# A change to a kernel

A Trainium2 kernel in raw Bass. Each change is traced through the code before it is run; then its result is given, and at the end why.

## The inputs

From the reference program:

~~~python
D_MODEL = 1024
BATCH = 1
SEQ = 512
DEPTH = 1
CHUNK = 64
POOL_WIDTH = D_MODEL // 2
POOL_GROUPS = 4
POOL_GROUP_DIM = POOL_WIDTH // POOL_GROUPS
POOL_WINDOWS = (2, 4, 8, 16)
CONV_WIDTH = D_MODEL // 2
CONV_K = 31
D_FF = 4 * D_MODEL
IN_COLS = POOL_WIDTH + 2 * CONV_WIDTH + 2 * D_MODEL
EPS = 1e-6
NSA_HEADS = 8
NSA_KV_GROUPS = 2
NSA_HPG = NSA_HEADS // NSA_KV_GROUPS
NSA_HEAD_DIM = 64
N_NSA_BRANCH = 3
CMP_LEN = 32
CMP_STRIDE = 16
CMP_HIDDEN = 128
SLC_LEN = 64
SLC_TOPK = 16
WINDOW = 512
Q_BLOCK = 128
FORCE_SCORE = 1.0e4
GLA_HEADS = 4
GLA_DK = 64
GLA_DV = 128
GLA_GATE_RANK = 16
GLA_GATE_TAU = 16.0
GLA_CHUNK = 64
ROPE_THETA = 500000.0
ROPE_DIM = NSA_HEAD_DIM // 4
D_FF_2 = (8 * D_MODEL + 3 * 256 - 1) // (3 * 256) * 256
NEG_INF = -1e30
NSA_Q_COLS = NSA_HEADS * NSA_HEAD_DIM
NSA_KV_COLS = N_NSA_BRANCH * 2 * NSA_KV_GROUPS * NSA_HEAD_DIM
NSA_GATE_COLS = NSA_HEADS * N_NSA_BRANCH
GLA_QK_COLS = GLA_HEADS * GLA_DK
GLA_V_COLS = GLA_HEADS * GLA_DV
def setup_inputs(seed=0):
    out = dict(first_inputs(seed))
    for name, value in second_inputs(seed + 1).items():
        if name != "x":
            out[name + "_2"] = value
    return out
def setup_inputs(seed=0):
    import zlib
    import numpy as np
    out = dict(_drawn_inputs(seed))
    spreads = {}
    factors = {'conv_b': 2.851,
     'conv_ln_b': 5.95,
     'norm_mix_2': 6.48,
     'cmp_pe_k_2': 8.0,
     'cmp_pe_v_2': 38.038,
     'cmp_k_w1_2': 3.97,
     'cmp_k_w2_2': 4.038,
     'gla_gate_b_2': 5.708,
     'gla_norm_2': 8.0,
     'norm_ffn_2': 17.057}
    for name, (base, spread) in spreads.items():
        noise = np.random.default_rng([zlib.crc32(name.encode()), seed]).standard_normal(out[name].shape)
        drawn = base * np.exp(spread * noise) if base else spread * noise
        out[name] = jnp.asarray(drawn.astype(out[name].dtype))
    for name, factor in factors.items():
        out[name] = (out[name] * factor).astype(out[name].dtype)
    return out
~~~

## The kernel

This version passes the check below. Parts that the changes do not touch are left out, as marked.

~~~python
import itertools
import numpy as np
import concourse.bass as bass
from concourse import mybir
from contextlib import ExitStack
P = 128
T = 512
D = 1024
KT = D // P
TT = T // P
POOL_G = 4
CONV_K = 31
# ... lines 13 to 18 left out
GLA_H, GLA_DK, GLA_DV = 4, 64, 128
# ... lines 20 to 40 left out
    def wait(self, eng, back=0):
# ... lines 42 to 77 left out
def build(nc, a, out):
    f32, f32r, bf16 = mybir.dt.float32, mybir.dt.float32r, mybir.dt.bfloat16
    ALU, ACT, AX = mybir.AluOpType, mybir.ActivationFunctionType, mybir.AxisListType
    ADD, SUB, MUL, MAX = ALU.add, ALU.subtract, ALU.mult, ALU.max
    def at(name, shape, dt, kb):
        return nc.alloc_sbuf_tensor_at(name, [P] + shape, dt, offset=16512 + int(kb * KB))
    def f(ap):
        return ap.bitcast(f32)
# ... lines 86 to 142 left out
    def S(name):
        if name not in sems:
            sems[name] = ctx.enter_context(nc.semaphore(name))
        return sems[name]
# ... lines 147 to 163 left out
    N_SLABS = s_at
# ... lines 165 to 206 left out
    A = at("gla_attn", [GLA_H, T], f32, R1 + 16)
# ... lines 208 to 210 left out
    VG = at("v_gla", [TT, GLA_H, GLA_DV], f32, R1 + 40)
# ... lines 212 to 214 left out
    QL, KL = at("q_level", [2, T], f32, R1 + 55), at("k_level", [2, T], f32, R1 + 59)
    QLS, KLS = [at("q_level_even", [2, T], f32, R1), QL], [at("k_level_even", [2, T], f32, R1 + 4), KL]
# ... lines 217 to 221 left out
    ST = at("gla_state", [2, 3, GLA_DV], f32, R1 + 63)
# ... lines 223 to 245 left out
    AHI, ALO = at("ffn_in_hi", [8, 4, T // 2], f32r, R1), at("ffn_in_lo", [8, 4, T // 2], f32r, R1 + 32)
    ASUM = at("ffn_in_sums", [4, 4, T // 2], f32, R1 + 48)
# ... lines 248 to 270 left out
    SCORE = [M[0:2], G[2:4]]
# ... lines 272 to 278 left out
    SIDE = [slice(0, HALF), slice(HALF, T)]
    FFN_ROOT, FFN_RSTD = 5, 3
    SF, N_W = PH["fgate0"][0], 11
    W_SLAB = [PH[f"fgate{w}"][0] - SF for w in range(N_W)]
    W_OF = {W_SLAB[w]: w for w in range(1, N_W)}
    SPLIT_AT = [SF + sum(3 if x in W_OF else 1 for x in range(f_)) for f_ in range(N_SLABS - SF + 1)]
# ... lines 285 to 287 left out
    ORDER = (1, 6, 7, 5, 2, 3, 4)
    JOINS = 8
    U2_AT, U3_AT, U4_AT, C22_AT, C11_AT, C12_AT, C21_AT, SCALED_AT = range(1, 9)
    def done_at(w, p):
        return 7 * (w - 1) + ORDER.index(p) + 1
# ... lines 293 to 300 left out
        before = 16 * sum(PIECES[x] for x in RING_SLABS if x < SF and SLOT[x] == f_ % 3 - 1) if f_ % 3 else 32
# ... lines 302 to 306 left out
    def _(sp):
        for t in range(TT):
            sp.dma_start(XTOK[:, t, :], a["x"][0, t * P:(t + 1) * P, :]).then_inc(S(f"x_loaded{t}"), 16)
        def load(s, pieces):
# ... lines 311 to 319 left out
            if s in PREV:
                sp.wait_ge(S("lo_done"), PREV[s] + 1)
# ... lines 322 to 391 left out
        def ffn_load(f_, pieces):
            if f_ == 0:
                sp.wait_ge(S("block_full"), BLOCKS_BEFORE[PH["wout"][0]])
            elif f_ == 1:
                sp.wait_ge(S("lo_done"), PH["wout"][0] + 4)
# ... lines 397 to 402 left out
        def gate_up_load(w):
            for n, src in enumerate((w_g, w_u)):
                f_ = W_SLAB[w] + n
# ... lines 406 to 424 left out
    def _(pe):
# ... lines 426 to 436 left out
        def slab(s, hi, lo, kts=range(KT), ready=None):
            pe.wait_ge(S("lo_done"), s + 1)
# ... lines 439 to 444 left out
        def first_slab(s, blocks, hi_base, lo_base):
# ... lines 446 to 449 left out
            for w in (hi_of, lo_of):
                if w is lo_of:
                    pe.wait_ge(S("lo_done"), s + 1)
# ... lines 453 to 471 left out
        def mean_rows(src, start, stop, bank=M[0]):
# ... lines 473 to 508 left out
        pe.wait_ge(S("lo_done"), s + 1)
# ... lines 510 to 524 left out
        def half_depth(name, j, hi, lo, first=0, count=4):
            s0, _, b0, _ = PH[name]
            pe.wait_ge(S("lo_done"), s0 + j + 1)
# ... lines 528 to 572 left out
        def half_spread(half, bank):
            rows = slice(64 * half, 64 * half + 64)
# ... lines 575 to 578 left out
        pe.wait_ge(S("lo_done"), PH["wo"][0] + 4)
# ... lines 580 to 591 left out
        def first_up():
            s, m = PH["up0"][0], PH["up0"][2]
            pe.wait_ge(S("lo_done"), s + 2)
# ... lines 595 to 637 left out
        pe.wait_ge(S("lo_done"), PH["down3"][0] + 4)
# ... lines 639 to 660 left out
        def first_in():
            blocks = [(s0, 0, m0), (s0 + 1, 0, m0 + 1), (s0 + 1, P, m0 + 2)]
            pe.wait_ge(S("lo_done"), s0 + 2)
# ... lines 664 to 696 left out
        pe.wait_ge(S("lo_done"), s0 + 3)
# ... lines 698 to 704 left out
        for j in range(2):
            rows = slice(32 * j, 32 * j + 32)
# ... lines 707 to 723 left out
        def level(l):
# ... lines 725 to 730 left out
            for j in range(2):
                banks = take(2 * j), take(2 * j + 1)
                last = TT // 2 - 1 if l < LEVELS else TT - 1
                for c in range(last + 1):
                    cs = slice(c * P, (c + 1) * P)
                    for q in range(2):
                        rows = slice(GLA_DK * q, GLA_DK * q + GLA_DK)
                        keys = KG_TURNED[rows, j, c // 2, :] if l == LEVELS and c % 2 else kl[rows, j, cs]
                        mm = nc.tensor.matmul(banks[q][:, cs], keys, ql[rows, j, cs], start=True, stop=True)
                        if c == last:
                            mm.then_inc(S("level_full"), 1)
        def half(j, b, inside=None, at_kt=0):
            s = s0 + j
            m = BLOCKS_BEFORE[s] + b
            if b == 0:
                pe.wait_ge(S("lo_done"), s + 1)
            gemm(s, m, range(KT), P * b, h(HHI), h(HLO), lambda n: inside() if inside and n == at_kt else None)
        def v_branch(i):
            pe.wait_ge(*evac_at(BLOCKS_BEFORE[s0 + 7] + 3 + 2 * i))
            to_tokens(VS[i], take(0), "vb_T")
        def gate_block(x):
            half(12 + x // 2, x % 2)
        for k in range(8):
            if k in (4, 6):
                half(7 + k // 2, 0, lambda: v_branch(k // 2 - 2), 4)
            elif k < LEVELS:
                half(7 + k // 2, k % 2)
            if k < LEVELS:
                level(k)
        half(10, 1, lambda: level(LEVELS), 2)
        pe.wait_ge(S("kl_ready"), 2 * LEVELS + 2)
        for j in range(2):
            to_tokens(KL[:, j, :], take(j), "k_T")
        half(11, 0)
        misc[0].wait(pe)
        misc[1].wait(pe)
        for j in range(2):
            bank = take(2 + j)
            for c in range(3):
                for q in range(2):
                    hd = 2 * j + q
                    mm = nc.tensor.matmul(bank[q * 64:q * 64 + 64, c * P:(c + 1) * P], KTOK[:, c, hd * 64:hd * 64 + 64],
                                          VG[:, c, hd, :], start=True, stop=True)
            mm.then_inc(S("update_full"), 1)
        half(11, 1)
        misc[2].wait(pe)
        misc[3].wait(pe)
        pe.wait_ge(S("ql_ready"), 2 * LEVELS + 2)
        for j in range(2):
            banks = take(2 * j), take(2 * j + 1)
# ... lines 781 to 793 stand in the diff
            pe.wait_ge(S("gla_sq_ready"), hd + 1)
            bank = take(0) if hd == 0 else bank
            nc.tensor.matmul(bank[32 * hd:32 * hd + 32, :], INV[128][:, 0:32], SQH[hd], start=True, stop=True).then_inc(S("gla_mean"), 1)
        gate_block(2)
        pe.wait_ge(S("gla_rstd"), 1)
        for hd in range(GLA_H):
            nc.tensor.matmul(take((hd + 1) % 4)[:], ONE32[32 * hd:32 * hd + 32, :], RS4[32 * hd:32 * hd + 32, :],
                             start=True, stop=True).then_inc(S("gla_rstd_full"), 1)
        gate_block(3)
        pe.wait_ge(*evac_at(BLOCKS_BEFORE[s0 + 11] + 1))
        gate_block(4)
        pe.wait_ge(S("cmp_loaded"), 16 * 4)
        pe.wait_ge(S("gpsimd_step"), WINDOWS_DONE)
        bank = take(2)
        for j in range(16):
            for kv in range(2):
                mm = nc.tensor.matmul(bank[64 * kv:64 * kv + 64, 0:P], ZP[:, kv, j, :], W1[kv][:, j, :], start=j == 0, stop=j == 15)
        mm.then_inc(S("hidden_full"), 1)
        gate_block(5)
        def gate_part(x, first, last):
            s = s0 + 12 + x // 2
            m, b = BLOCKS_BEFORE[s] + x % 2, x % 2
            if first == 0:
                pe.wait_ge(S("lo_done"), s + 1)
                pe.wait_ge(evac[m % 4], m // 4 + 1)
            for n in range(first, last):
                w, y = ((hi_of, HHI), (hi_of, HLO), (lo_of, HHI))[n % 3]
                mm = nc.tensor.matmul(G[m % 4][:], w(s)[:, n // 3, P * b:P * b + P], y[:, n // 3, :], start=n == 0, stop=n == 23)
            if last == 24:
                mm.then_inc(S("block_full"), 1)
        misc[2].wait(pe)
        nc.tensor.transpose(take(3)[:, 0:P], HX[:], IDENT[:]).then_inc(S("hidden_T"), 1)
        gate_part(6, 0, 8)
        misc[3].wait(pe)
        bank = take(0)
        for g in range(2):
            mm = nc.tensor.matmul(bank[64 * g:64 * g + 64, 0:N_CMP], W2[0][:], HXT[:, g, 0:N_CMP], start=True, stop=True)
        mm.then_inc(S("kc_full"), 1)
        bank = take(1)
# ... lines 833 to 838 left out
        banks = take(2), take(3)
        for g in range(2):
            nc.tensor.matmul(banks[g][:].rearrange("p (t h n) -> p t h n", h=4, n=32), IDENTB[:],
                             CMPMB[:].unsqueeze(2).broadcast_to([P, TT, 4, 32]), start=True, stop=False)
        for t in range(TT):
            for q in range(4):
                o = P * t + 32 * q
                for g in range(2):
                    mm = nc.tensor.matmul(banks[g][:, o:o + N_CMP], QR[64 * g:64 * g + 64, q, t * P:(t + 1) * P],
# ... lines 848 to 860 left out
        def gate_matmuls(first, last):
            for x in range(first, last):
                bl, kt, n = x // 24, x % 24 // 3, x % 3
                m, s = mM + bl, sM + bl // 2
                if x % 48 == 0:
                    pe.wait_ge(S("lo_done"), s + 1)
# ... lines 867 to 878 left out
        def scores(step):
            t, i, q = step // 8, step % 8 // 4, step % 4
            banks, w = SCORE[step % 2], t * P
            if step >= 2:
                pe.wait_ge(S("exp_done"), 2 * step - 2)
            for g in range(2):
                rows = slice(64 * g, 64 * g + 64)
                nc.tensor.matmul(banks[g][:, 0:w + P], QT[rows, q, w:w + P], KR[rows, i, 0:w + P],
# ... lines 887 to 934 left out
        for j in range(4):
            pe.wait_ge(S("lo_done"), s0 + j + 1)
# ... lines 937 to 943 left out
        def right_of(t, tsum, p, pair):
            if p in (5, 6, 4):
                return tsum[:, (5, 6, 4).index(p), pair, :]
            c0 = P * (p in (7, 3))
            return t[:, 2 * pair + (p in (2, 3)), c0:c0 + P]
        def product(w, p):
            f_ = W_SLAB[w]
            pe.wait_ge(S("lo_done"), SPLIT_AT[f_] + PART_OF[p])
            n = done_at(w, p) - 5
            if n >= 0:
                pe.wait_ge(*p_read(n // 7 + 1, ORDER[n % 7]))
            bank, a_ = p_bank(w, p), LEFT_OF[p]
            for pair in range(4):
                hi = right_of(FHI_[f_ % 2], FSUMH[w % 2], p, pair)
                lo = right_of(FLO_[f_ % 3], FSUML[w % 2], p, pair)
                for n, (w_, x) in enumerate(((hi, AHI), (hi, ALO), (lo, AHI))):
                    mm = nc.tensor.matmul(bank[:, 0:HALF], w_, x[:, a_, pair, :], start=pair == 0 and n == 0,
                                          stop=pair == 3 and n == 2)
            mm.then_inc(S("products"), 1)
        def up_block(w, b, between=lambda k: None):
            f_, m = W_SLAB[w] + 1, PH[f"fup{w}"][2] + b
            if b == 0:
                pe.wait_ge(S("lo_done"), SPLIT_AT[f_] + 1)
            pe.wait_ge(evac[m % 4], m // 4 + 1)
            for k in range(KT):
                between(k)
                a_ = 2 * (k % 2)
                for n, (w_, x) in enumerate(((FHI_[f_ % 2], AHI), (FHI_[f_ % 2], ALO), (FLO_[f_ % 3], AHI))):
# ... lines 972 to 974 left out
        def down_block(c, j, b):
            f_ = PH[f"fdown_{c}"][0] - SF + j
            m = PH[f"fdown_{c}"][2] + 4 * j + b
            if b == 0:
                pe.wait_ge(S("lo_done"), SPLIT_AT[f_] + 1)
# ... lines 980 to 984 left out
                for n, (w, x) in enumerate(((FHI_[f_ % 2], ACTH), (FHI_[f_ % 2], ACTL), (FLO_[f_ % 3], ACTH))):
                    mm = nc.tensor.matmul(G[m % 4][:], wide(w)[:, k, P * b:P * b + P], x[:, e, :],
                                          start=k == 0 and n == 0, stop=k == 3 and n == 2)
            mm.then_inc(S("block_full"), 1)
        def last_down(j, b, first, last):
            f_, m = PH["fdown2"][0] - SF + j, PH["fdown2"][2] + 2 * j + b
            if first == 0:
                pe.wait_ge(S("lo_done"), SPLIT_AT[f_] + 1)
                pe.wait_ge(evac[m % 4], m // 4 + 1)
            for n in range(first, last):
                k, (w, x) = n // 3, ((FHI_[f_ % 2], ACTH), (FHI_[f_ % 2], ACTL), (FLO_[f_ % 3], ACTH))[n % 3]
                if j == 0 and n % 3 == 0:
                    pe.wait_ge(S("hlo_ready"), fbase + 16 + k + 1)
                mm = nc.tensor.matmul(G[m % 4][:], w[:, k, P * b:P * b + P], x[:, k, :], start=n == 0, stop=n == 17)
            if last == 18:
                mm.then_inc(S("block_full"), 1)
        def tile(t, k):
            return t[:, 2 * (k % 2):2 * (k % 2) + 2, k // 2, :]
        def first_gate(b, k):
            m = PH["fgate0"][2] + b
            for n, (w_, x) in enumerate(((FHI_[0], AHI), (FHI_[0], ALO), (FLO_[0], AHI))):
                mm = nc.tensor.matmul(G[m % 4][:].rearrange("p (a n) -> p a n", n=HALF), w_[:, k, P * b:P * b + P], tile(x, k),
                                      start=k == 0 and n == 0, stop=k == KT - 1 and n == 2)
            return mm
        pe.wait_ge(S("lo_done"), SPLIT_AT[0] + 1)
        for b in range(2):
            pe.wait_ge(evac[(PH["fgate0"][2] + b) % 4], (PH["fgate0"][2] + b) // 4 + 1)
            for k in range(KT - 1):
                pe.wait_ge(S("ffn_in_lo"), k + 1)
                first_gate(b, k)
        pe.wait_ge(S("ffn_in_lo"), KT)
        for b in range(2):
            first_gate(b, KT - 1).then_inc(S("block_full"), 1)
        pe.wait_ge(S("sq_added"), 3 * KT)
        mean_rows(SQA[:], True, False)
        pe.wait_ge(S("ysq_ready"), 2 * KT)
# ... lines 1021 to 1028 stand in the diff
            if w in LAST_W[0:4]:
                for j in range(2):
                    for b in range(4):
                        down_block(LAST_W.index(w), j, b)
        last_down(0, 0, 0, 12)
        last_down(0, 1, 0, 12)
        last_down(0, 0, 12, 18)
        last_down(0, 1, 12, 18)
        for j in (1, 2):
            for b in range(2):
                last_down(j, b, 0, 18)
        E_SLAB = N_SLABS - 1 - SF
        def end_block(q):
            half, b = q // 2, q % 2
            pe.wait_ge(evac[(END + q) % 4], (END + q) // 4 + 1)
            cols = slice(half * HALF, (half + 1) * HALF)
            for k in range(6):
                for n, (w, x) in enumerate(((FHI_[E_SLAB % 2], ACTH), (FHI_[E_SLAB % 2], ACTL), (FLO_[E_SLAB % 3], ACTH))):
                    mm = nc.tensor.matmul(GE[q][:, 0:HALF], w[:, k, P * b:P * b + P], x[:, k, cols],
                                          start=k == 0 and n == 0, stop=k == 5 and n == 2)
            mm.then_inc(S("block_full"), 1)
        def end_mean(half, src, start, stop):
            for t in range(2):
                tok = slice((2 * half + t) * P, (2 * half + t + 1) * P)
                mm = nc.tensor.matmul(MEAN_BANKS[half][:, t:t + 1], src[:, tok], INV[1024][:, 0:1],
                                      start=start and t == 0, stop=stop and t == 1)
            return mm
        def out_cols(t, ks):
            for k in ks:
                mm = nc.tensor.transpose(OUT_BANKS[2 * t + k // 4][:, (k % 4) * P:(k % 4 + 1) * P], XG[:, k, t * P:(t + 1) * P], IDENT[:])
            if k % 4 == 3:
                mm.then_inc(S("out_T"), 1)
        pe.wait_ge(S("lo_done"), SPLIT_AT[E_SLAB] + 1)
        for q in range(3):
            end_block(q)
        pe.wait_ge(S("x_gained"), KT + 6)
        pe.wait_ge(S("end_gained"), 2)
# ... lines 1066 to 1091 left out
    def _(act):
# ... lines 1093 to 1205 left out
        for k in range(KT):
# ... lines 1207 to 1215 left out
            cols = SIDE[0] if k >= 6 else slice(0, T)
# ... lines 1217 to 1251 left out
        nc.scalar.activation(RSTD[:], M[2][:], ACT.Copy).then_inc(S("mlp_rstd"), 1)
# ... lines 1253 to 1280 left out
        for k in range(KT):
# ... lines 1282 to 1291 left out
            cols = SIDE[0] if k >= 6 else slice(0, T)
# ... lines 1293 to 1322 left out
        nc.scalar.activation(RSTD[:], M[2][:], ACT.Copy).then_inc(S("mlp_rstd"), 1)
# ... lines 1324 to 1339 left out
        for j in range(2):
            act.wait_ge(read[2 + j], 1)
            same.inc(A_(SQ[j][:], QL[:, j, :], ACT.Abs))
# ... lines 1343 to 1354 left out
        def v_out(hd):
            act.wait_ge(S("v_T"), hd + 1)
            A_(VG[:, :, hd, :], M[hd][:].rearrange("p (c d) -> p c d", d=P), ACT.Copy).then_inc(read[hd], 1)
# ... lines 1358 to 1421 left out
        act.wait_ge(S("gla_out_full"), 4)
# ... lines 1423 to 1510 left out
        def hi_space(f_):
            if f_ == 0:
                act.wait_ge(S("lo_done"), PH["wout"][0] + 3)
# ... lines 1514 to 1517 left out
        def even_hi(f_):
            hi_space(f_)
            act.wait_ge(S("summed"), 2 * W_OF[f_] - 1)
            A_(upper(FHI_[f_ % 2], 0), upper(FRAW[f_ % 3], 0), ACT.Copy).then_inc(S("hi_done"), 1)
        def sums_hi(f_):
            act.wait_ge(S("summed"), 2 * W_OF[f_])
            A_(FSUMH[W_OF[f_] % 2][:], FSUM[W_OF[f_] % 2][:], ACT.Copy).then_inc(S("hi_done"), 1)
        def odd_hi(f_):
            A_(upper(FHI_[f_ % 2], 1), upper(FRAW[f_ % 3], 1), ACT.Copy).then_inc(S("hi_done"), 1)
        def down_hi(f_):
            if f_ < N_SLABS - SF:
                hi_space(f_)
                act.wait_ge(*ffn_raw_full(f_))
                A_(part(FHI_[f_ % 2], SF + f_), part(FRAW[f_ % 3], SF + f_), ACT.Copy).then_inc(S("hi_done"), 1)
        def gained(tile):
            if tile >= 2:
                act.wait_ge(S("ffn_in_part"), tile // 2)
            A_(XGN[:, tile % 2, :], XT[:, tile, :], ACT.Copy, scale=col("norm_ffn_2", tile)).then_inc(S("x_gained"), 1)
        def input_sums_hi(pair):
            act.wait_ge(S("ffn_in_part"), pair + 1)
            A_(AHI[:, 4:8, pair, :], ASUM[:, :, pair, :], ACT.Copy).then_inc(S("ffn_in_hi"), 1)
        for k in range(KT):
            if k in (0, 2, 4):
                split_hi(s0 + k // 2 + 1)
            if k == 6:
                down_hi(0)
            if k == KT - 1:
                A_(TMP16[:, 0:1], EPSB[:], ACT.Sqrt)
                down_hi(1)
            act.wait_ge(*evac_at(b0 + k))
            A_(AHI[:, 2 * (k % 2):2 * (k % 2) + 2, k // 2, :], XT[:, k, :].rearrange("p (a n) -> p a n", n=HALF), ACT.Copy,
               scale=col("norm_ffn_2", k)).then_inc(S("ffn_in_hi"), 1)
            last(k, b0 + k, 0)
            if k in (2, 4):
                gained(k - 2)
                gained(k - 1)
            if k in (3, 5):
                input_sums_hi((k - 3) // 2)
# ... lines 1556 to 1563 stand in the diff
                act.wait_ge(S("joined"), JOINS * (w - 2) + C11_AT)
            A_(JP1[:], p_bank(w, 1)[:, 0:HALF], ACT.Copy).then_inc(S("copied"), 1)
        def gate_tanh(w, b):
            act.wait_ge(S("joined"), JOINS * (w - 1) + SCALED_AT)
            A_(SQ[b][:], FGATE[:, b, :], ACT.Tanh, scale=0.5).then_inc(S("ffn_tanh"), 1)
        def act_hi(w, b):
            act.wait_ge(*evac_at(PH[f"fup{w}"][2] + b))
            A_(ACTH[:, (2 * w + b) % KT, :], FUP[:, b, :], ACT.Copy, scale=0.5).then_inc(S("fhi_ready"), 1)
# ... lines 1572 to 1583 stand in the diff
            f_ = W_SLAB[w]
            down_hi(f_ + 1)
            copy_p1(w)
            if w - 1 not in LAST_W:
                act_hi(w - 1, 1)
            if f_ + 2 in W_OF:
                even_hi(f_ + 2)
                sums_hi(f_ + 2)
            else:
                down_hi(f_ + 2)
            gate_tanh(w, 0)
            gate_tanh(w, 1)
            if f_ + 2 in W_OF:
                odd_hi(f_ + 2)
            act_hi(w, 0)
            if w in LAST_W[0:4]:
                down_hi(f_ + 3)
                act_hi(w, 1)
                even_hi(f_ + 4)
                sums_hi(f_ + 4)
                odd_hi(f_ + 4)
        act_hi(N_W - 1, 1)
        s0, _, b0, _ = PH["fdown2"]
        last = x_square(3 * KT)
        for k in range(6):
            if k % 2 == 0:
                down_hi(s0 - SF + k // 2 + 1)
            last(k, b0 + k, 0)
            A_(XG[:, k, :], XT[:, k, :], ACT.Copy, scale=col("norm_final_2", k)).then_inc(S("x_gained"), 1)
        A_(TMP16[:, 0:1], EPSB[:], ACT.Sqrt)
        def end_square(q):
            act.wait_ge(*evac_at(END + q))
            cols = slice(q // 2 * HALF, (q // 2 + 1) * HALF)
            A_(SQE[:, q % 2, cols], XT[:, 6 + q % 2, cols], ACT.Square).then_inc(S("end_squared"), 1)
        def end_root(half):
            act.wait_ge(S("mean_ready"), 7 + half)
# ... lines 1620 to 1634 left out
    def _(dve):
        V = nc.vector
# ... lines 1637 to 1644 left out
        def split_lo(s):
            if s < N_SLABS:
                dve.wait_ge(S("hi_done"), s + 1)
                V.tensor_tensor(part(lo_of(s), s), part(raw_of(s), s), f(part(hi_of(s), s)), SUB).then_inc(S("lo_done"), SLABS_AT[s])
# ... lines 1649 to 1697 left out
        dve.wait_ge(S("lo_done"), 1)
        for k in range(KT):
            dve.wait_ge(S("hhi_ready"), k + 1)
            V.tensor_tensor(HLO[:, k, :], HN[:, k, :], f(HHI[:, k, :]), SUB).then_inc(S("hlo_ready"), 1)
# ... lines 1702 to 1739 left out
        def pooled(g):
            dve.wait_ge(S("window_summed"), g + 1)
            total, u, w = S2[g % 2], UP[g % 2], 2 << g
            V.scalar_tensor_tensor(PLD[:, g, 16:T], total[:, 32:16 + T], 1.0 / w, u[:, 32:16 + T], MUL, SUB)
# ... lines 1744 to 1747 left out
            V.tensor_tensor(PLD[:, g, 0:16], TMP16[:], u[:, 16:32], SUB).then_inc(S("pooled_ready"), 1)
# ... lines 1749 to 1779 left out
        for g in range(POOL_G):
            dve.wait_ge(S("pool_hi_ready"), g + 1)
            V.scalar_tensor_tensor(PLO[:, g, :], M[g][:], col("pool_scale", g), f(PHI[:, g, :]), MUL, SUB).then_inc(S("pool_lo_ready"), 1)
# ... lines 1783 to 1785 left out
        for c in range(CC):
            V.tensor_tensor(CV[:, c, :], CV[:, c, :], M[0][:], SUB).then_inc(S("centred"), 1)
# ... lines 1788 to 1805 left out
        for c in range(CC):
            dve.wait_ge(S("ln_tanh"), c + 1)
            V.scalar_tensor_tensor(CV[:, c, :], SQ[c % 2][:], 1.0, CV[:, c, :], ADD, MUL).then_inc(S("silu_ready"), 1)
            if c:
                dve.wait_ge(S("chi_ready"), c)
                V.scalar_tensor_tensor(CLO[:, c - 1, :], CV[:, c - 1, :], 0.5, f(CHI[:, c - 1, :]), MUL, SUB).then_inc(S("clo_ready"), 1)
# ... lines 1812 to 1814 left out
        V.scalar_tensor_tensor(CLO[:, CC - 1, :], CV[:, CC - 1, :], 0.5, f(CHI[:, CC - 1, :]), MUL, SUB).then_inc(S("clo_ready"), 1)
# ... lines 1816 to 1819 left out
        def merged_lo(k):
            dve.wait_ge(S("hhi_ready"), KT + k + 1)
            V.scalar_tensor_tensor(HLO[:, k, :], HS[k % 2][:], 0.5, f(HHI[:, k, :]), MUL, SUB).then_inc(S("hlo_ready"), 1)
# ... lines 1823 to 1829 left out
        def merge(name, hi_base, scale):
            s0, n, b0, bps = PH[name]
            for i in range(n // 2):
                for j in range(2):
# ... lines 1834 to 1841 left out
                    for q in range(2):
                        k = 2 * j + q
                        dve.wait_ge(S("hhi_ready"), hi_base + k + 1 + 4 * i)
                        V.scalar_tensor_tensor(HLO[:, k + 4 * i, :], HS[k % 2][:], scale, f(HHI[:, k + 4 * i, :]), MUL, SUB).then_inc(S("hlo_ready"), 1)
# ... lines 1846 to 1848 left out
        for j in range(4):
            if j == 3:
                for i in range(2):
                    s = PH["up0"][0] + 1 + i
                    dve.wait_ge(S("early_hi"), i + 1)
                    V.tensor_tensor(lo_of(s)[:], raw_of(s)[:], f(hi_of(s)[:]), SUB)
# ... lines 1855 to 1886 left out
        for k in range(KT):
            dve.wait_ge(S("hhi_ready"), 2 * KT + k + 1)
            V.scalar_tensor_tensor(HLO[:, k, :], XT[:, k, :], col("norm_mlp_pre", k), f(HHI[:, k, :]), MUL, SUB).then_inc(S("hlo_ready"), 1)
        scaled[0] += KT
        invert_rows(2)
        dve.wait_ge(S("mlp_rstd"), 1)
        def up_evac(ch):
            def evacuate(j, m, i):
# ... lines 1895 to 1898 left out
                V.tensor_tensor(FLO[ch % 2][:, j + 4 * i, :], FF[j % 2][:], f(FHI[ch % 2][:, j + 4 * i, :]), SUB).then_inc(S("hlo_ready"), 1)
# ... lines 1900 to 1913 left out
        for k in range(6):
            if k % 2 == 0:
                split_lo(s0 + k // 2 + 1)
            if k == 4:
                dve.wait_ge(S("early_hi"), 3)
                for lo, raw, hi in zip(small_groups(SMW, 16), small_groups(SMRAW, 0), small_groups(SMW, 0)):
                    V.tensor_tensor(lo, raw, f(hi), SUB)
# ... lines 1921 to 1954 left out
        for k in range(KT):
            dve.wait_ge(S("u_hi_ready"), k + 1)
            V.scalar_tensor_tensor(ULO[:, k, :], XT[:, k, :], col("norm_mix_2", k), f(UHI[:, k, :]), MUL, SUB).then_inc(S("u_lo_ready"), 1)
# ... lines 1958 to 1961 left out
        dve.wait_ge(S("mlp_rstd"), 2)
# ... lines 1963 to 1970 left out
        for k in range(KT):
            dve.wait_ge(S("hhi_ready"), 3 * KT + k + 1)
            V.tensor_tensor(HLO[:, k, :], HN[:, k, :], f(HHI[:, k, :]), SUB).then_inc(S("hlo_ready"), 1)
# ... lines 1974 to 1980 left out
        for j in range(2):
            dve.wait_ge(S("decay_in"), j + 1)
            V.tensor_scalar(QL[:, j, :], M[2 + j][:], col("gla_gate_b_2", j), None, ADD).then_inc(read[2 + j], 1)
# ... lines 1984 to 1987 left out
        for j in range(2):
            dve.wait_ge(S("softplus_ready"), j + 1)
            step.inc(V.scalar_tensor_tensor(QL[:, j, :], QL[:, j, :], 0.0, HS[j][:], ALU.min, SUB))
            step.wait(dve)
            V.tensor_tensor_scan(CUM[:, j, :], RESET[:], QL[:, j, :], 0.0, MUL, ADD).then_inc(S("cum_ready"), 1)
# ... lines 1993 to 1998 left out
        def distance(l):
            n = P >> l if l < LEVELS else P
            at_ = n // 2 - 1 if l < LEVELS else P - 1
            for j in range(2):
# ... lines 2003 to 2006 left out
                V.tensor_tensor(chunks(HS[j][:], n), c, c[:, :, at_:at_ + 1].broadcast_to([P, T // n, n]), SUB).then_inc(S("dd_ready"), 1)
# ... lines 2008 to 2015 left out
        def pick(l):
            for hd in range(GLA_H):
                dve.wait_ge(S("level_full"), 4 * l + hd + 1)
                if l < LEVELS:
                    h = 64 >> l
                    late = A[:, hd, :].rearrange("p (r b x) -> p r b x", r=2, x=2 * h)[:, :, :, h:2 * h]
                    mask = LEVM[:, l, :].rearrange("p (b x) -> p b x", x=h).unsqueeze(1).broadcast_to([P, 2, P // h, h])
                    V.copy_predicated(late, mask, M[hd][:, 0:T // 2].rearrange("p (r b x) -> p r b x", r=2, x=h)).then_inc(read[hd], 1)
                else:
                    for odd in range(2):
                        mask = (LEVM[:, l, ::-1] if odd else LEVM[:, l, :]).unsqueeze(1).broadcast_to([P, 2, P])
                        ins = V.copy_predicated(chunks(A[:, hd, :])[:, odd:TT:2, :], mask, chunks(M[hd][:])[:, odd:TT:2, :])
# ... lines 2028 to 2047 left out
        for j in range(2):
            dve.wait_ge(S("q_decay"), j + 1)
            V.tensor_tensor(QL[:, j, :], QG[:, j, :], SQ[j][:], MUL).then_inc(S("ql_ready"), 1)
        split(12)
        dve.wait_ge(S("chunk_decay"), 2)
        for j in range(2):
            dve.wait_ge(S("update_full"), j + 1)
            u = M[2 + j]
            step.inc(V.tensor_copy(ST[:, j, 0, :], u[:, 0:P]))
            step.wait(dve)
            step.inc(V.scalar_tensor_tensor(ST[:, j, 1, :], ST[:, j, 0, :], EL[:, j, 1:2], u[:, P:2 * P], MUL, ADD))
            step.wait(dve)
            V.scalar_tensor_tensor(ST[:, j, 2, :], ST[:, j, 1, :], EL[:, j, 2:3], u[:, 2 * P:3 * P], MUL, ADD).then_inc(read[2 + j], 1)
# ... lines 2061 to 2101 left out
        for hd in range(GLA_H):
            dve.wait_ge(S("ob_hi_ready"), hd + 1)
            V.scalar_tensor_tensor(OBLO[:, hd, :], OSB[:, hd, :], 0.5, f(OBHI[:, hd, :]), MUL, SUB).then_inc(S("ob_lo_ready"), 1)
        for g in range(2):
# ... lines 2106 to 2112 left out
            V.tensor_tensor(PC[:, :, 4 * g:4 * g + 4, :], x, mx.unsqueeze(3).broadcast_to([P, TT, 4, 32]), SUB).then_inc(read[2 + g], 1)
# ... lines 2114 to 2150 left out
        def oa_lo(t):
            dve.wait_ge(S("oa_hi_ready"), t + 1)
            cols = slice(t * P, (t + 1) * P)
            V.tensor_tensor(OALO[:, :, cols], M[3][:].rearrange("p (q n) -> p q n", n=P), f(OAHI[:, :, cols]), SUB).then_inc(S("oa_lo_ready"), 1)
# ... lines 2155 to 2159 left out
            if s + 1 < STEPS:
                factor(s + 1)
            if s and s % 8 == 0:
                oa_lo(s // 8 - 1)
            probs_copy(s, 1)
            if s + 2 < STEPS:
                row_max(s + 2)
        oa_lo(TT - 1)
        dve.wait_ge(S("lo_done"), PH["branch2"][0] + 1)
        merge("branch2", 4 * KT, 0.5)
        def add_to_x(j, m, i):
            full(m, i, 4)
            x = XT[:, j + 4 * i, :]
            V.tensor_tensor(x, x, G[m % 4][:], ADD).then_inc(evac[m % 4], 1)
        def even_lo(f_):
            dve.wait_ge(S("hi_done"), SPLIT_AT[f_] + 1)
            V.tensor_tensor(upper(FLO_[f_ % 3], 0), upper(FRAW[f_ % 3], 0), f(upper(FHI_[f_ % 2], 0)), SUB).then_inc(S("lo_done"), 1)
        def sums_lo(f_):
            dve.wait_ge(S("hi_done"), SPLIT_AT[f_] + 2)
            V.tensor_tensor(FSUML[W_OF[f_] % 2][:], FSUM[W_OF[f_] % 2][:], f(FSUMH[W_OF[f_] % 2][:]), SUB).then_inc(S("lo_done"), 1)
        def odd_lo(f_):
            dve.wait_ge(S("hi_done"), SPLIT_AT[f_] + 3)
            V.tensor_tensor(upper(FLO_[f_ % 3], 1), upper(FRAW[f_ % 3], 1), f(upper(FHI_[f_ % 2], 1)), SUB).then_inc(S("lo_done"), 1)
        def down_lo(f_):
            if f_ < N_SLABS - SF:
                dve.wait_ge(S("hi_done"), SPLIT_AT[f_] + 1)
                V.tensor_tensor(part(FLO_[f_ % 3], SF + f_), part(FRAW[f_ % 3], SF + f_), f(part(FHI_[f_ % 2], SF + f_)), SUB).then_inc(S("lo_done"), 1)
        X11, X12, X21, X22 = (XGN[:, b, SIDE[half]] for half in range(2) for b in range(2))
        def input_sums(pair):
            dve.wait_ge(S("x_gained"), 2 * pair + 2)
            s1, s2, s3, s4 = (ASUM[:, n, pair, :] for n in range(4))
            step.inc(V.tensor_tensor(s1, X21, X22, ADD))
            V.tensor_tensor(s3, X11, X21, SUB)
            step.wait(dve)
            step.inc(V.tensor_tensor(s2, s1, X11, SUB))
            step.wait(dve)
# ... lines 2196 to 2202 stand in the diff
            V.scalar_tensor_tensor(ALO[:, a_, k // 2, :], XT[:, k, :].rearrange("p (a n) -> p a n", n=HALF), col("norm_ffn_2", k),
                                   f(AHI[:, a_, k // 2, :]), MUL, SUB).then_inc(S("ffn_in_lo"), 1)
        s0, _, b0, _ = PH["wout"]
        for k in range(KT):
            if k:
                ffn_in_lo(k - 1)
            if k in (0, 2, 4):
                split_lo(s0 + k // 2 + 1)
            if k == 6:
                down_lo(0)
            if k == KT - 1:
                down_lo(1)
            add_to_x(k, b0 + k, 0)
            if k in (3, 5):
                input_sums((k - 3) // 2)
            if k in (4, 6):
                input_sums_lo((k - 4) // 2)
        ffn_in_lo(KT - 1)
        input_sums(2)
        invert_rows(FFN_ROOT)
        fbase = H2 + 2 * KT
        def join(w, p, out_, added):
            dve.wait_ge(S("products"), done_at(w, p))
            V.tensor_tensor(out_, added, p_bank(w, p)[:, 0:HALF], ADD).then_inc(S("joined"), 1)
        def join_u2(w):
            dve.wait_ge(S("copied"), w)
            join(w, 6, JU2[:], JP1[:])
        def join_u3(w):
            dve.wait_ge(S("joined"), JOINS * (w - 1) + U2_AT)
            join(w, 7, JU3[:], JU2[:])
        def join_u4_c22(w):
            join(w, 5, JU4[:], JU2[:])
            dve.wait_ge(S("joined"), JOINS * (w - 1) + U3_AT)
            join(w, 5, FGATE[:, 1, SIDE[1]], JU3[:])
        def join_c11(w):
            join(w, 2, FGATE[:, 0, SIDE[0]], JP1[:])
        def join_c12(w):
            dve.wait_ge(S("joined"), JOINS * (w - 1) + U4_AT)
            join(w, 3, FGATE[:, 1, SIDE[0]], JU4[:])
        def join_c21(w):
            join(w, 4, FGATE[:, 0, SIDE[1]], JU3[:])
        def scale(w):
            dve.wait_ge(S("joined"), JOINS * (w - 1) + C21_AT)
            for b in range(2):
                ins = V.tensor_tensor(FGATE[:, b, :], FGATE[:, b, :], RSTD[:], MUL)
            ins.then_inc(S("joined"), 1)
        def silu(w, b):
            dve.wait_ge(S("ffn_tanh"), 2 * w + b + 1)
            step.inc(V.scalar_tensor_tensor(FGATE[:, b, :], SQ[b][:], 1.0, FGATE[:, b, :], ADD, MUL))
            step.wait(dve)
            step.inc(V.tensor_tensor(FGATE[:, b, :], FGATE[:, b, :], RSTD[:], MUL))
        def gated(w, b):
            m = PH[f"fup{w}"][2] + b
            full(m)
            step.wait(dve)
            V.tensor_tensor(FUP[:, b, :], FGATE[:, b, :], G[m % 4][:], MUL).then_inc(evac[m % 4], 1)
        def act_lo(w, b):
            tile = 2 * w + b
            dve.wait_ge(S("fhi_ready"), F2 + tile + 1)
            V.scalar_tensor_tensor(ACTL[:, tile % KT, :], FUP[:, b, :], 0.5, f(ACTH[:, tile % KT, :]), MUL, SUB).then_inc(S("hlo_ready"), 1)
        def up_lo(f_, half):
            dve.wait_ge(S("hi_done"), SPLIT_AT[f_] + 1)
# ... lines 2265 to 2282 stand in the diff
            f_, open_ = W_SLAB[w], w - 1 not in LAST_W
            if open_:
                gated(w - 1, 1)
                act_lo(w - 1, 0)
            up_lo(f_ + 1, 0)
            join_u2(w)
            up_lo(f_ + 1, 1)
            join_u3(w)
            if open_:
                act_lo(w - 1, 1)
            join_u4_c22(w)
            join_c11(w)
            join_c12(w)
            join_c21(w)
            scale(w)
            if f_ + 2 in W_OF:
                even_lo(f_ + 2)
                sums_lo(f_ + 2)
                odd_lo(f_ + 2)
            else:
                down_lo(f_ + 2)
            silu(w, 0)
            silu(w, 1)
            gated(w, 0)
            if w in LAST_W[0:4]:
                b0 = PH[f"fdown_{LAST_W.index(w)}"][2]
                gated(w, 1)
                act_lo(w, 0)
                down_lo(f_ + 3)
                add_to_x(0, b0, 0)
                act_lo(w, 1)
                add_to_x(1, b0 + 1, 0)
                add_to_x(2, b0 + 2, 0)
                add_to_x(3, b0 + 3, 0)
                even_lo(f_ + 4)
                add_to_x(4, b0 + 4, 0)
                sums_lo(f_ + 4)
# ... lines 2320 to 2331 left out
        def end_add(q):
            full(END + q)
            k, cols = 6 + q % 2, slice(q // 2 * HALF, (q // 2 + 1) * HALF)
# ... lines 2335 to 2350 left out
    def _(pool):
# ... lines 2352 to 2371 left out
        for k in range(KT):
            ins = Q.tensor_tensor(lo_of(0)[:, k, :], raw_of(0)[:, k, :], f(hi_of(0)[:, k, :]), SUB)
        ins.then_inc(S("lo_done"), 1)
# ... lines 2375 to 2394 left out
        def add_squares(n, mean_at, ready):
            pool.wait_ge(S("mean_ready"), mean_at)
            Q.memset(SQA[:], 0.0).then_inc(S("sq_added"), 1)
            for j in range(KT - 1 if n < 3 else KT - 2):
                pool.wait_ge(*ready(j))
                pool.wait_ge(S("sq_added"), KT * n + 1 + j)
                cols = SIDE[0] if n < 2 and j == KT - 2 else slice(0, T)
# ... lines 2402 to 2413 left out
        Q.memset(A[:], 0.0).then_inc(S("gpsimd_prepared"), 1)
# ... lines 2415 to 2441 left out
        pool.wait_ge(S("gla_out_full"), GLA_H)
# ... lines 2443 to 2456 left out
        pool.wait_ge(S("cos_ready"), 2)
        pe0 = ROW0["cmp_pe_k_2"]
        PE_COLS = PV[:, pe0:pe0 + 32].rearrange("p (k j) -> p k j", j=16)
        for i in range(2):
            gstep.inc(Q.tensor_copy(PES[64 * i:64 * i + 64], PE_COLS[64 - 64 * i:128 - 64 * i]))
            gstep.wait(pool)
        gstep.inc(Q.memset(ZP[:].rearrange("p k j (g n) -> p (k j g) n", n=32)[:, :, N_CMP:32], 0.0))
        for kv in range(2):
            pool.wait_ge(*evac_at(mk + kv))
            for g in range(2):
                rows = slice(64 * g, 64 * g + 64)
                sub = RAWC[rows, kv, :].rearrange("p (n j h) -> p h j n", j=8, h=2)
                for h in range(2):
                    pe_cols = (PE_COLS if g == h else PES)[rows, kv, :]
                    for jj in range(2):
                        gstep.wait(pool)
                        gstep.inc(Q.tensor_tensor(ZP[64 * h:64 * h + 64, kv, 8 * jj:8 * jj + 8, 32 * g:32 * g + N_CMP],
                                              sub[:, h, :, jj:jj + N_CMP],
                                              pe_cols[:, 8 * jj:8 * jj + 8].unsqueeze(2).broadcast_to([64, 8, N_CMP]), ADD))
        assert gstep.n == WINDOWS_DONE
        gstep.wait(pool)
        for n in range(2, 6):
            cos_part(n)
        Q.memset(VBD[:], 0.0).then_inc(S("gpsimd_prepared"), 1)
        sM = PH["merge_a"][0]
        def merge_split_lo(s):
            pool.wait_ge(S("hi_done"), s + 1)
            pool.wait_ge(S("lo_done"), s)
            for k in range(0, KT, 2):
                ins = Q.tensor_tensor(lo_of(s)[:, k:k + 2, :], raw_of(s)[:, k:k + 2, :], f(hi_of(s)[:, k:k + 2, :]), SUB)
            ins.then_inc(S("lo_done"), 1)
        for j in range(1, 5):
            merge_split_lo(sM + j)
        merge_sum("branch2", KT, H2 + KT)
        add_squares(2, 5, lambda j: (S("ysq_ready"), KT + j + 1))
        def weight_sums(w):
# ... lines 2493 to 2499 stand in the diff
            gstep.wait(pool)
            Q.tensor_tensor(b12, b22, b12, SUB).then_inc(S("summed"), 1)
            gstep.inc(Q.tensor_tensor(t[:, 1, :, :], b22, t[:, 0, :, :], SUB))
            gstep.wait(pool)
            Q.tensor_tensor(t[:, 2, :, :], b21, t[:, 1, :, :], SUB).then_inc(S("summed"), 1)
        for w in range(1, N_W):
            weight_sums(w)
        add_squares(3, 6, lambda j: (S("ysq_ready"), 2 * KT + j + 1))
        for b in range(2):
            pool.wait_ge(S("end_squared"), b + 1)
            pool.wait_ge(S("sq_added"), 4 * KT - 1 + b)
            Q.tensor_tensor(SQA[:, 0:HALF], SQA[:, 0:HALF], SQE[:, b, 0:HALF], ADD).then_inc(S("sq_added"), 1)
    ctx.close()
_CONSTS = constants()
_OUT = (1, T, D)
def kernel(**inputs):
    import concourse.bacc as _bacc
    from concourse import mybir as _mybir
    from concourse.bass_utils import run_bass_kernel_spmd as _run
    nc = _bacc.Bacc("TRN2", target_bir_lowering=False, num_devices=1)
    arrays = {name: np.ascontiguousarray(v) for name, v in inputs.items()}
    rows = np.concatenate([np.asarray(inputs[name]).reshape(-1, P) for name, _ in ROWS])
    conv_rows = np.asarray(inputs["conv_w"])[0].reshape(CONV_K * CC, P)
    setup = np.zeros((P, 3, P), np.float32)
    setup[:, 0], setup[:len(rows), 1], setup[:len(conv_rows), 2] = np.eye(P), rows, conv_rows
    arrays["setup"] = setup.reshape(P, -1)
    arrays.update(_CONSTS)
    aps = {}
    for name, v in arrays.items():
        aps[name] = nc.dram_tensor(f"in_{name}", v.shape, _mybir.dt.from_np(v.dtype), kind="ExternalInput").ap()
    out = nc.dram_tensor("out", _OUT, _mybir.dt.float32, kind="ExternalOutput").ap()
    build(nc, aps, out)
    r = _run(nc, [{f"in_{name}": v for name, v in arrays.items()}], core_ids=[0])
    return r.results[0]["out"]
~~~

## The check

Each version is built for the chip and then run in the instruction-level simulator with its race detector on. The run must end, and the outputs must be finite and agree with the reference within bounds. A version can fail by a data race, a semaphore race, a deadlock, NaN or inf, wrong values, a read of memory that it has not written, or a refusal by the build. The simulator fills memory that was never written with NaN and refuses most reads of bytes that still belong to an earlier tile.

## Change 1, to the kernel above

~~~diff
--- before.py
+++ after.py
@@ -781,13 +781,14 @@
             for c in range(TT):
                 cs = slice(c * P, (c + 1) * P)
                 for q in range(2):
-                    mm = nc.tensor.matmul(banks[q][:, cs], VG[:, c, 2 * j + q, :], A[:, 2 * j + q, cs], start=True, stop=c == 0)
+                    nc.tensor.matmul(banks[q][:, cs], VG[:, c, 2 * j + q, :], A[:, 2 * j + q, cs], start=c == 0, stop=False)
+            for c in range(1, TT):
+                cs = slice(c * P, (c + 1) * P)
                 for q in range(2):
-                    if c:
-                        mm = nc.tensor.matmul(banks[q][:, cs], ST[64 * q:64 * q + 64, j, c - 1, :], QL[64 * q:64 * q + 64, j, cs],
-                                              start=False, stop=True)
-                        if c == TT - 1:
-                            mm.then_inc(S("gla_out_full"), 1)
+                    mm = nc.tensor.matmul(banks[q][:, cs], ST[64 * q:64 * q + 64, j, c - 1, :], QL[64 * q:64 * q + 64, j, cs],
+                                          start=False, stop=c == TT - 1)
+                    if c == TT - 1:
+                        mm.then_inc(S("gla_out_full"), 1)
         gate_block(0)
         gate_block(1)
         for hd in range(GLA_H):
@@ -1021,8 +1022,11 @@
         mean_rows(SQ[1][:], False, True).then_inc(S("mean_ready"), 1)
         up_block(0, 0, lambda k: spread_rstd(M[1], FFN_ROOT) if k == 3 else None)
         up_block(0, 1)
+        product(1, 1)
+        pe.wait_ge(S("mlp_rstd"), FFN_RSTD)
+        pe.wait_ge(S("ffn_sums_split"), 4)
         for w in range(1, N_W):
-            for p in ORDER:
+            for p in ORDER[1 if w == 1 else 0:]:
                 product(w, p)
             for b in range(2):
                 up_block(w, b)
@@ -1556,8 +1560,14 @@
         gained(4)
         gained(5)
         root_of_rows(6, FFN_ROOT)
+        even_hi(2)
+        input_sums_hi(2)
+        gained(6)
+        gained(7)
+        sums_hi(2)
         act.wait_ge(S("rstd_spread"), FFN_ROOT)
         A_(RSTD[:], M[1][:], ACT.Copy).then_inc(S("mlp_rstd"), 1)
+        input_sums_hi(3)
         def copy_p1(w):
             act.wait_ge(S("products"), done_at(w, 1))
             if w > 1:
@@ -1572,12 +1582,6 @@
         for b in range(2):
             act.wait_ge(*evac_at(PH["fgate0"][2] + b))
             A_(SQ[b][:], FGATE[:, b, :], ACT.Tanh, scale=0.5).then_inc(S("ffn_tanh"), 1)
-            input_sums_hi(2 + b)
-            if b == 0:
-                gained(6)
-                gained(7)
-        even_hi(2)
-        sums_hi(2)
         odd_hi(2)
         act_hi(0, 0)
         for w in range(1, N_W):
@@ -2196,7 +2200,7 @@
             V.tensor_tensor(s4, X12, s2, SUB).then_inc(S("ffn_in_part"), 1)
         def input_sums_lo(pair):
             dve.wait_ge(S("ffn_in_hi"), SUMS_HI_AT[pair])
-            V.tensor_tensor(ALO[:, 4:8, pair, :], ASUM[:, :, pair, :], f(AHI[:, 4:8, pair, :]), SUB)
+            V.tensor_tensor(ALO[:, 4:8, pair, :], ASUM[:, :, pair, :], f(AHI[:, 4:8, pair, :]), SUB).then_inc(S("ffn_sums_split"), 1)
         def ffn_in_lo(k):
             dve.wait_ge(S("ffn_in_hi"), TILE_HI_AT[k])
             a_ = slice(2 * (k % 2), 2 * (k % 2) + 2)
@@ -2265,18 +2269,18 @@
             ins = V.tensor_tensor(upper(FLO_[f_ % 3], half), upper(FRAW[f_ % 3], half), f(upper(FHI_[f_ % 2], half)), SUB)
             if half:
                 ins.then_inc(S("lo_done"), 1)
+        even_lo(2)
+        input_sums_lo(2)
+        input_sums(3)
+        sums_lo(2)
         dve.wait_ge(S("mlp_rstd"), FFN_RSTD)
         for b in range(2):
             m = PH["fgate0"][2] + b
             full(m)
             V.tensor_tensor(FGATE[:, b, :], G[m % 4][:], RSTD[:], MUL).then_inc(evac[m % 4], 1)
-        input_sums_lo(2)
-        input_sums(3)
         input_sums_lo(3)
         silu(0, 0)
         silu(0, 1)
-        even_lo(2)
-        sums_lo(2)
         odd_lo(2)
         gated(0, 0)
         for w in range(1, N_W):
@@ -2493,7 +2497,7 @@
             f_ = W_SLAB[w]
             pool.wait_ge(*ffn_raw_full(f_))
             if w == 2:
-                pool.wait_ge(S("lo_done"), SPLIT_AT[W_SLAB[1]] + 1)
+                pool.wait_ge(S("ffn_in_part"), 4)
             raw, t = FRAW[f_ % 3], FSUM[w % 2]
             b11, b12, b21, b22 = (raw[:, k:KT:2, c:c + P] for k in range(2) for c in (0, P))
             gstep.inc(Q.tensor_tensor(t[:, 0, :, :], b12, b11, SUB))
~~~

### Trace

1. Hunks, in order.
 - GLA output: `banks[q]` gets four VG×A matmuls first (start only at c=0, stop False), then three ST×QL matmuls. `gla_out_full` stays on the last one.
 - PE: `product(1, 1)` is hoisted, new waits on `mlp_rstd` and `ffn_sums_split` follow it, and `ORDER[1:]` is used for w=1.
 - ACT: `even_hi(2)`, `input_sums_hi(2)`, gained 6 and 7 and `sums_hi(2)` move before the RSTD copy, and `input_sums_hi(3)` right after it. A matching removal follows.
 - DVE: `input_sums_lo` increments `ffn_sums_split`. `even_lo(2)`, `input_sums_lo(2)`, `input_sums(3)` and `sums_lo(2)` move before the `mlp_rstd` wait.
 - Pool: at w=2 the wait becomes `ffn_in_part` 4 in place of `lo_done`.

2. Do the new flags lose a partial sum? For bank q, c=0 with start clears the written bits of the whole 2 KiB bank over four quadrants, then writes columns 0..127 and sets their bits. c=1 (128..255), c=2 and c=3 (384..511) meet clear bits, so they overwrite and set. That is the Trainium skill's PSUM rule for groups sharing a bank with disjoint columns and one `first_mm`. Then c=1..3 of ST×QL meet set bits and add. No later start touches the bank, so the sums hold. Column block 0 gets only VG×A, as before.

3. Block 0 ends without a stop of its own. The PSUM page says `last_mm` has no observable effect, and the bank's final matmul carries stop. The increment sits at c=3 for each q: 2 per j, 4 in all, which matches `gla_out_full` 4. Matmuls complete in program order, so each increment covers its bank.

4. Operands and row tiles: ST and QL at rows 64q both have K=64, and the output is 128 partitions. Bank q receives half-row matmuls only from rows 64q, so two different half-row tiles never write one bank. The full-row VG matmuls share rows with either half. ST and QL readiness comes from `misc[2]`, `misc[3]` and `ql_ready`, all waited on above the loop.

5. `product(1, 1)`: f_=2, and it waits on `lo_done` at `SPLIT_AT[2] + PART_OF[1]`. PART_OF is not printed. `right_of` gives t[:, 2*pair, 0:P], the even k tiles, which `even_lo(2)` splits. The left operand should be x's even tiles, first half (a_=0), since C11 is formed as p1 + p2. LEFT_OF is left out, but a native piece was finished at `ffn_in_lo` 8. `done_at(1,1)` is 1, so n=-4 and no bank wait is taken.

6. Which bank does it write? p_bank is unseen. The back-off n = done_at - 5 makes product i wait for the read of product i-4, a ring of four. With M[0] first, its last contents are the mean rows, read by ACT in `root_of_rows`. `even_hi(2)` follows that on ACT's strict FIFO and increments `hi_done`; DVE's `even_lo(2)` waits on it, and PE waits on `lo_done`. So the read of M[0] is ordered before the write. M[1] holds the rstd spread until ACT's copy. The old code covered it because `lo_done` for slab 2 came after DVE's `mlp_rstd` wait; that cover is gone for product 1. For product(1,6) onward the new `pe.wait_ge(S("mlp_rstd"), FFN_RSTD)` restores it. The count is 3, from two earlier printed copies and this one. The placement after exactly one product fits M[0] then M[1]; the line itself is not shown.

7. Sums operands: products using AHI/ALO[4:8] were covered by `sums_lo` following `input_sums_lo(3)`. Now `sums_lo(2)` precedes it. ASUM sits at R1+48 and ALO[4:8] at R1+32+16=R1+48, so the split is in place and an early PE read would see raw sums. Increments of `ffn_sums_split`: pair 0 at k=4, pair 1 at k=6, then pairs 2 and 3, giving 4. PE waits on 4 before the first remaining product, and DVE has waited on ffn_in_hi, covering AHI. Closed by that wait.

8. Semaphore order: `ffn_in_hi` goes tiles 0-3 (4), sum 0 (5), tiles 4-5 (7), sum 1 (8), tiles 6-7 (10), sum 2 (11), sum 3 (12). The old order was identical, so SUMS_HI_AT stays right. `hi_done` and `lo_done` for slab 2 stay even, sums, odd. `ffn_in_part` comes from DVE only.

9. Deadlock, walked.
 - PE: means go out, and `up_block(0,0)` at k=3 needs the inverted rows. DVE's `invert_rows` precedes all moved work, and ACT's root too.
 - ACT `even_hi(2)` needs `summed` 1 and slab space (hi_space lines partly left out). FHI[0] was last used by gate 0, whose blocks precede the means. Even a wait on up 0 could be met, because up 0 needs no RSTD copy.
 - ACT `input_sums_hi(2)` and `gained(6)` need `ffn_in_part` 3, from `input_sums(2)`, fed by gained 4 and 5. `sums_hi(2)` needs `summed` 2, from Pool's w=1.
 - DVE `input_sums(3)` needs `x_gained` 8, which ACT gives before `sums_hi(2)`. `sums_lo(2)` needs `sums_hi(2)`.
 - ACT copies RSTD once spread, then `input_sums_hi(3)` finds `ffn_in_part` 4.
 - DVE passes `mlp_rstd`, evacuates the gates, and `input_sums_lo(3)` finds 12. PE gets 4. No cycle.

10. DVE same-engine reads: `input_sums_lo(3)` reads ASUM pair 3, written by DVE itself. ACT's increment to 12 followed its wait on `ffn_in_part` 4, so the loop through ACT fences it. `silu` still waits on tanh, which waits on evac. In `input_sums`, s2 and s4 retain their step waits.

11. XGN: `gained(6)` and `gained(7)` overwrite both tiles after `ffn_in_part` 3, the last increment of `input_sums(2)`; s3's read is ahead of it in DVE's FIFO. RSTD, SQ and FGATE are not touched by the moved work.

12. Pool at w=2 writes FSUM[0] and FRAW[1] in place. What did the old `lo_done` wait protect? Addresses are left out. It came after `input_sums(3)` and its split, so XGN underneath FSUM[0] is the likely reason, and `ffn_in_part` 4 is the end of XGN's last reads. ASUM cannot lie underneath, since those bytes become ALO. FRAW[1] has its own `ffn_raw_full`. For w=3, FSUM[1] must wait for `sums_lo(2)`: its slab is at least 6, whose raw slot reuses slab 3 or later, split after slab 2.

13. Earlier writes by `even_lo(2)` and `sums_lo(2)` (FLO[2], FSUML[1]): they follow `hi_done` after the root, so PE is past wout, gate 0 and the mean rows. RSTD-era readers of those bytes are not shown.

14. Weighing: no printed line gives a fault. The riskiest access is PE writing M[1] and reading ALO[4:8] earlier; both are closed by the two new PE waits. What remains uncertain is p_bank and FSUM's placement. The forecast is a pass.

Verdict before the run: it passes the check (chance of passing: 85 in 100).

### Result

The version passed the check. It also gave the right result on a Trainium2 chip.

## Why change 1 passed

A near version failed with a data race:

~~~text
PsumBankConflict: PSUM bank conflict (core 0): PE WRITE(misc1) and the earlier Activation READ(misc1) both use PSUM bank 5, partitions 0-31, and nothing orders them: the earlier instruction is Activation instruction #607 and engine PE is only synchronized with Activation instructions through #606.
Prior Instruction I-10171 : ACT Activation wait:S[rstd_spread]>=5 out=[dt.float32@rstd_80_set:[[512, 128], [1, 512]]] in=[dt.float32@misc1_set:[[512, 128], [1, 512]], 0, 1, 0] func=ActivationFunctionType.Copy  update:S[mlp_rstd]++1
[cut]
~~~

From that version to this one:

~~~diff
--- before.py
+++ after.py
@@ -1023,6 +1023,9 @@
         up_block(0, 0, lambda k: spread_rstd(M[1], FFN_ROOT) if k == 3 else None)
         up_block(0, 1)
+        product(1, 1)
+        pe.wait_ge(S("mlp_rstd"), FFN_RSTD)
+        pe.wait_ge(S("ffn_sums_split"), 4)
         for w in range(1, N_W):
-            for p in ORDER:
+            for p in ORDER[1 if w == 1 else 0:]:
                 product(w, p)
             for b in range(2):
@@ -2198,5 +2201,5 @@
         def input_sums_lo(pair):
             dve.wait_ge(S("ffn_in_hi"), SUMS_HI_AT[pair])
-            V.tensor_tensor(ALO[:, 4:8, pair, :], ASUM[:, :, pair, :], f(AHI[:, 4:8, pair, :]), SUB)
+            V.tensor_tensor(ALO[:, 4:8, pair, :], ASUM[:, :, pair, :], f(AHI[:, 4:8, pair, :]), SUB).then_inc(S("ffn_sums_split"), 1)
         def ffn_in_lo(k):
             dve.wait_ge(S("ffn_in_hi"), TILE_HI_AT[k])
~~~

The weakest point is PE writing PSUM bank 5 (`misc1`, the trace's `M[1]`) while ACT still copies the spread rstd out of it.

The kernel before this change made PE wait for `lo_done` of slab 2. DVE gave that only after `dve.wait_ge(S("mlp_rstd"), FFN_RSTD)`, so the copy was over. The change puts `even_lo(2)` and `sums_lo(2)` ahead of that wait, and the cover is lost.

The near version's message shows the gap: PE is synchronized with ACT through #606, and #607 is `A_(RSTD[:], M[1][:], ACT.Copy)`. In the code `sums_hi(2)` stands just before that copy and reaches PE through `sums_lo(2)`, so the PE write is likely `product(1, 6)`; the message does not name it.

`pe.wait_ge(S("mlp_rstd"), FFN_RSTD)` closes this for every product after the first. `product(1, 1)` stays before the wait and needs another bank; `p_bank` is not printed.

The second wait, `ffn_sums_split` at 4, keeps products that use `ALO[:, 4:8]` behind the four in-place splits. Without it that read would be open too (not run alone).

The rule is on the PSUM skill page and in the message: two engines on one bank and quadrant must be ordered.

The trace in hindsight. Step 6 decided it: it names `M[1]`, the lost cover and the wait that restores it, as the near version's message confirms. Step 7 closes the `ALO` sums with the count 4.



Step 6 guessed the bank of `product(1, 1)` and the ACT read of the mean rows; the pass settles in the simulator that this product meets no unordered access. Step 5 rested on unseen `PART_OF` and `LEFT_OF`, step 12 guessed what lies under `FSUM[0]`, and step 13 left earlier readers open; the simulator found no race in any of them. The right result on the chip agrees with the flags argument of steps 2 and 3.

To carry over. When a split or evacuation is moved ahead of a semaphore wait on one engine, check which other engine relied on that wait through it, for PSUM banks as well as operands, and find the direct wait that replaces it.
